# A change to a kernel

A Trainium2 kernel in raw Bass. Each change is traced through the code before it is run; then its result is given, and at the end why.

## The inputs

From the reference program:

~~~python
D_MODEL = 1024
BATCH = 1
SEQ = 2048
DEPTH = 1
DEC_BATCH = 8
DEC_SEQ = 16
PAST_LEN = 1024
CHUNK = 64
N_BAND = 8
A_WIN = N_BAND * CHUNK
D_MIX = D_MODEL
GROUP_W = D_MIX // 4
H_A = 4
DH_A = GROUP_W // H_A
REL_CLIP = 128
H_B = 4
DH_B = GROUP_W // H_B
H_C = 4
P_C = GROUP_W // H_C
G_C = 2
N_C = 128
CONV_C = 4
XBC_W = GROUP_W + 2 * G_C * N_C
G_D = 4
DG_D = GROUP_W // G_D
SPAT = 128
D_FF = ((8 * D_MODEL // 3 + 127) // 128) * 128
CONV_F = 3
IN_SIZES = (GROUP_W, GROUP_W, GROUP_W, GROUP_W, GROUP_W, GROUP_W, GROUP_W, H_B, H_B, GROUP_W, XBC_W, H_C, GROUP_W, GROUP_W)
W_IN_COLS = sum(IN_SIZES)
EPS = 1e-6
NEG = -1e30
kernel_name = 'hybrid_chunk_streaming_encoder_step'
~~~

The reference program's inputs, by name, type and shape:

~~~text
x_prompt: float32 [1, 2048, 1024]
x_sample: float32 [8, 16, 1024]
c_prompt: float32 [1, 1024]
c_sample: float32 [8, 1024]
cache_a_k: float32 [1, 8, 512, 4, 64]
cache_a_v: float32 [1, 8, 512, 4, 64]
state_b_c: float32 [1, 8, 4, 64, 64]
state_b_n: float32 [1, 8, 4, 64]
state_b_m: float32 [1, 8, 4]
state_c_ssm: float32 [1, 8, 4, 64, 128]
state_c_conv: float32 [1, 8, 3, 768]
state_ffn_conv: float32 [1, 8, 2, 2816]
w_ada: float32 [1, 1024, 6144]
b_ada: float32 [1, 6144]
g_norm_mix: float32 [1, 1024]
g_norm_ffn: float32 [1, 1024]
w_in: float32 [1, 1024, 3340]
w_out: float32 [1, 1024, 1024]
a_rel_bias: float32 [1, 4, 257]
b_i_bias: float32 [1, 4]
b_f_bias: float32 [1, 4]
b_norm_g: float32 [1, 256]
c_conv_w: float32 [1, 4, 768]
c_conv_b: float32 [1, 768]
c_dt_bias: float32 [1, 4]
c_a_log: float32 [1, 4]
c_d_skip: float32 [1, 4]
c_norm_g: float32 [1, 256]
d_norm_g: float32 [1, 256]
d_w_s: float32 [1, 4, 128, 128]
d_b_s: float32 [1, 4, 128]
f_w_gate: float32 [1, 1024, 2816]
f_w_up: float32 [1, 1024, 2816]
f_conv_w: float32 [1, 3, 2816]
f_conv_b: float32 [1, 2816]
f_w_down: float32 [1, 2816, 1024]
g_final: float32 [1024]
~~~

## The kernel

This version passes the check below. Parts that the changes do not touch are left out, as marked.

~~~python
from contextlib import ExitStack
import concourse.bass as bass
from concourse import mybir
F32 = mybir.dt.float32
F32R = mybir.dt.float32r
ALU = mybir.AluOpType
ACT = mybir.ActivationFunctionType
AX = mybir.AxisListType.X
P = 128
D = 1024
KD = D // P
SEQ = 2048
NT = SEQ // P
# ... lines 14 to 23 left out
KF = FF // P
# ... lines 25 to 33 left out
class Steps:
    def __init__(self, engine, sem):
        self.engine, self.sem, self.base, self.count, self.per_tile = engine, sem, 0, 0, None
        self.last = None
# ... lines 38 to 57 left out
class Tile:
    def __init__(self, pair, parity):
        self.pair, self.parity = pair, parity
        self.i = pair * 2 + parity
        self.first = isinstance(pair, int) and self.i == 0
        self.done = self.i + 1
    def nth(self, k, per):
        return self.i * per + (k + 1)
def new_pools(nc, ctx, prefix=""):
    def sb(name, shape, dt=F32):
        return ctx.enter_context(nc.sbuf_tensor(prefix + name, list(shape), dt))
    def ps(name, shape, dt=F32):
        return ctx.enter_context(nc.psum_tensor(prefix + name, list(shape), dt))
    return sb, ps
def make_constants(nc, sb, sem):
    c = {
        "ident": sb("ident", [P, P]),
# ... lines 75 to 84 left out
    made, cut = sem("const_made"), sem("const_cut")
# ... lines 86 to 115 left out
def rel_bias_rows(nc, sem, A, S, rev, ext):
# ... lines 117 to 127 left out
    def kept(engine):
# ... lines 129 to 141 left out
TOK_W, CHAN_W = sum(w for _, w in TOK_PIECES), 2 * XW
# ... lines 143 to 145 left out
class TokenWeights:
    def __init__(self, A, sem, raw, w_hi, w_lo):
        self.raw = raw
        self.w_hi, self.w_lo = w_hi, w_lo
        self.view = A["w_in"][0].rearrange("(k p) n -> k p n", p=P)
        self.s_in = [sem(f"w_tok_loaded{k}") for k in range(KD)]
        self.s_hi, self.s_lo = sem("w_tok_hi"), sem("w_tok_lo")
    def load(self, sp, k):
        at = 0
        for first, width in TOK_PIECES:
            sp.dma_start(self.raw[:, k, at:at + width], self.view[k][:, first:first + width]).then_inc(self.s_in[k], 16)
            at += width
    def high(self, nc, act, k):
        act.wait_ge(self.s_in[k], 16 * len(TOK_PIECES))
        nc.scalar.activation(self.w_hi[:, k, 0:TOK_W], self.raw[:, k, 0:TOK_W], ACT.Copy).then_inc(self.s_hi, 1)
    def low(self, nc, dve, k):
        dve.wait_ge(self.s_hi, k + 1)
        nc.vector.tensor_tensor(self.w_lo[:, k, 0:TOK_W], self.raw[:, k, 0:TOK_W],
                                self.w_hi[:, k, 0:TOK_W], ALU.subtract).then_inc(self.s_lo, 1)
def projections(nc, sem, A, O, S, c, keep, par, w_hi, w_lo, cd, w_tok, rel_spread, rel_stored):
    NTT = NT + 1
    ORDER = (3, 0, 1, 2)
# ... lines 168 to 170 left out
    NGR, CU, RING, TW = len(GROUPS), 12, 12, 3 * P
# ... lines 172 to 177 left out
    with ExitStack() as ctx:
        sb, ps = new_pools(nc, ctx, "p_")
# ... lines 180 to 194 left out
        acc = [m1[:, 1536 + n * TW:1536 + (n + 1) * TW] for n in range(2)]
# ... lines 196 to 223 left out
        turned = ps("turned", [P, KD, P])
# ... lines 225 to 383 left out
        def _(act):
# ... lines 385 to 395 left out
            def high(n):
                act.wait_ge(s_ht, n + 1)
                if n >= 2:
                    act.wait_ge(s_u, NUN * (n - 1))
                a.activation(th_hi[n % 2], ht[n % 2], ACT.Copy).then_inc(s_hi, 1)
# ... lines 401 to 559 left out
        def _(dve):
# ... lines 561 to 583 left out
            def low(n):
                dve.wait_ge(s_hi, n + 1)
                v.tensor_tensor(th_lo[n % 2], ht[n % 2], th_hi[n % 2], ALU.subtract).then_inc(s_lo, 1)
# ... lines 587 to 626 left out
            def convolve(g, k):
                m = KX * g + k
                n, at = (P, P) if g == 0 else (TW, 0)
                to, taps = acc[m % 2], par["taps"]
# ... lines 631 to 728 left out
                v.tensor_scalar(diag[:, 0, :], c["ident"][0:G, 0:G], gr[:, R_E, P - 1:P], None, ALU.mult).then_inc(s_gd, 1)
                v.tensor_scalar(diag[:, 1, :], c["ident"][0:G, 0:G], gr[:, R_E + 3, P - 1:P], None, ALU.mult).then_inc(s_gd, 1)
# ... lines 731 to 737 left out
            v.tensor_copy(repeat.rearrange("k (b t) -> k b t", b=NB), spread(c["ident"][0:TS, 0:TS], 1, NB)).then_inc(s_set, 1)
# ... lines 739 to 812 left out
        def _(pe):
            t = nc.tensor
            def turn(n):
                if n:
                    pe.wait_ge(s_xn, n)
                    pe.wait_ge(s_ht, n)
                for k in range(KD):
                    last = t.transpose(turned[:, k, :], xn[n % 2][:, k * P:(k + 1) * P], c["ident"][:])
                last.then_inc(s_t, 1)
# ... lines 822 to 912 left out
            def chan_unit(g, u):
                e, w = CU * g + u, width(g)
                bank = ORDER[u % 4]
# ... lines 916 to 920 left out
                for k in range(KD):
# ... lines 922 to 928 left out
                    hi, lo, dst = hl_hi[:, slot, 0:w], hl_lo[:, slot, 0:w], unit[:, bank, 0:w]
# ... lines 930 to 1011 left out
class Conditioning:
    def __init__(self, nc, ctx):
        sb, _ = new_pools(nc, ctx, "c_")
        self.x0, gate0, self.xn0, gate1 = (sb(n, [P, D]) for n in ("x0", "gate0", "xn0", "gate1"))
        self.gate_rows = [gate0, gate1]
        late0 = sb("late0", [P, 4, 512])
        self.cond_t, self.fold = sb("cond_t", [P, KD, GW_PE]), sb("fold", [P, NS])
        self.g_ffn = sb("g_ffn", [P, KD])
        who0 = sb("to_who0", [P, P])
        sb("pad", [P, TOK_W + 360])
        late1 = sb("late1", [P, 4, 512])
        self.to_who = [who0, sb("to_who1", [P, P])]
        self.w_late = [late0, late1]
        self.mod = late0
        self.bias, self.cond = late1[:, 0:2, :], late1[0:NS, 2:4, :].rearrange("p a n -> p (a n)")
        rel = late0[0:H, 1:4, :].rearrange("p a n -> p (a n)")
        self.rel_ext, self.rel_rev = rel[:, 0:768], rel[:, 768:1025]
        self.g_mix, self.rows = sb("g_mix", [P, KD]), sb("rows", [5 * KX + 2 * KD, P])
        self.ss, self.mean, self.rstd = sb("ss", [P, 1]), sb("mean", [P, 1]), sb("rstd", [P, 1])
        self.w = [sb(f"w_ada{j}", [P, KD, 512]) for j in range(2)]
def modulation(nc, sem, A, S, c, const_program, keep, par, cd, w_in):
    with ExitStack() as ctx:
        _, ps = new_pools(nc, ctx)
# ... lines 1035 to 1137 left out
                    nc.vector.tensor_copy(par["taps"][:].rearrange("p n k -> p (n k)"), rows_ps[:, 0:5 * KX]).then_inc(s_rowsk, 1)
# ... lines 1139 to 1197 left out
def sample_stage(nc, sem, A, O, S, c, par, w_raw, k_turned, w_hi, w_lo, p_stored, m_first):
    NG = NB // 2
    SB = HIST + TS
    with ExitStack() as ctx:
        sb, ps = new_pools(nc, ctx, "s_")
# ... lines 1203 to 1233 left out
        hb, sq, sums = sb("hb", [P, H, DH]), sb("sq", [P, H, DH]), sb("sums", [P, H])
# ... lines 1235 to 1250 left out
        E = {n: sem("s_" + n) for n in names}
# ... lines 1252 to 1642 left out
        def _(dve):
# ... lines 1644 to 1683 left out
            v.tensor_scalar(u_in[:, 1, :], m[0:H, B_Q, 2 * P:3 * P], row_par[:, 2:3], None, ALU.add).then_inc(E["rows_in"], 1)
# ... lines 1685 to 1826 left out
            for k in range(KD - 1, 3, -1):
                dve.wait_ge(E["w_high"], KD - k)
                v.tensor_tensor(w_lo[:, k, :], w_raw[:, k, :], w_hi[:, k, :], ALU.subtract).then_inc(E["w_low"], 1)
def mixers(nc, sem, A, O, S, c, keep, par, w_raw, w_hi, w_lo, m_first, ffn_first):
    NM = NT + 1
# ... lines 1832 to 1834 left out
    with ExitStack() as ctx:
        sb, ps = new_pools(nc, ctx, "m_")
# ... lines 1837 to 1839 left out
        qa, qb = [m_first.qa0, sb("qa1", [P, 2, P])], [m_first.qb0, sb("qb1", [P, 2, P])]
        tok, xc = [m_first.tok0, sb("tok1", [P, T_W])], [m_first.xc0, sb("xc1", [P, KX, P])]
# ... lines 1842 to 1848 stand in the diff
        mask = sb("mask", [P, P])
        kbt, qs = sb("kbt", [P, 2, P]), sb("qs", [P, 2, P])
# ... lines 1851 to 1854 left out
        den, d2, sums, ssb, var, rsb = (sb(n, [P, H]) for n in ("den", "d2", "sums", "ssb", "var", "rsb"))
        hb, sq = sb("hb", [P, H, DH]), sb("sq", [P, H, DH])
        yz, ssc, rsc_m, rsc = sb("yz", [P, GW]), sb("ssc", [P, 1]), sb("rsc_m", [P, 1]), sb("rsc", [P, 1])
        ss2, rs2_m, rs2 = sb("ss2", [P, 1]), sb("rs2_m", [P, 1]), sb("rs2", [P, 1])
        y = [sb(f"y{j}", [P, 3 * GW]) for j in range(2)]
# ... lines 1860 to 1865 stand in the diff
        flat = m[:].rearrange("p b n -> p (b n)")
        B_P, B_PV, B_O, B_G, B_H = 3, 4, 5, 6, 7
        names = """scores odd_tail odd_scores xs_turned y_turned kb_turned cb_done qk_done out_done probs_turned pv_done nums_done ys_done states_ps
            h2_turned xs_kept kb_kept yt_hi yt_lo prob_done prob_kept dec_added dec_exp sq_c sq2 xn2 h2_half max_done weights
            w_out_low gt_made out_read x2_done nums_read yb_var yz_done yb_done yc_done states_done normed ya_high ya_low ya_used masked decayed_c
            q_scaled v1_made v1w_made xdt_made xwl_made rstd_b rstd_c rstd_2 h2_stored finals
            skip_made setup_dve setup_pool dve act pool gate_loaded ssm_turned ssm_kept""".split()
        E = {n: sem("m_" + n) for n in names}
        s_k = [m_first.s_k] + [sem(f"m_k_loaded{j}") for j in range(1, 4)]
        s_q, s_tok, s_xc, s_bc = ([first, sem(f"m_{n}_loaded1")] for first, n in (
# ... lines 1876 to 1892 left out
        def _(sp):
# ... lines 1894 to 1934 left out
            def store_h2(mm):
                rows = slice(SEQ, SEQ + P) if mm == 0 else cols(mm - 1)
                sp.wait_ge(E["h2_half"], 2 * mm + 2)
                sp.dma_start(S["h2t"][:, :, rows], h2[:]).then_inc(E["h2_stored"], 16)
            def load_feed_forward():
                sp.wait_ge(E["h2_stored"], 16 * (NT - 1))
                sp.wait_ge(E["max_done"], H * NT)
                sp.wait_ge(E["scores"], 2 * NT)
                sp.wait_ge(E["odd_scores"], 2 * NT)
                sp.wait_ge(E["pv_done"], 2 * NT)
                sp.wait_ge(E["states_done"], NT)
                sp.wait_ge(E["ys_done"], NT)
                sp.wait_ge(E["yb_done"], NT)
                sp.wait_ge(E["yc_done"], NT)
                sp.wait_ge(E["y_turned"], 2 * NM)
                ffn_first.load(sp)
# ... lines 1951 to 1969 left out
            for n in range(NM + 1):
                if n < NM:
                    if n + 1 < NT:
                        if n == 0:
                            sp.wait_ge(E["y_turned"], 2)
                        load_tok(n + 1)
# ... lines 1976 to 1981 stand in the diff
                    load_q(n + 2)
                    load_xc(n + 2)
                    load_bc(n + 2)
# ... lines 1985 to 1991 stand in the diff
                if 1 <= n and n + 1 < NM:
                    load_x(n + 1)
        def stored(engine):
            engine.wait_ge(E["finals"], 16 * (2 * H + 1))
            engine.wait_ge(s_x2[0], 16 * (NM // 2 + 1))
            engine.wait_ge(s_x2[1], 16 * (NM // 2))
            engine.wait_ge(E["h2_stored"], 16 * NM)
        @block.tensor
        def _(pe):
# ... lines 2001 to 2013 left out
            def scores(i, a):
                nk = blocks(i)
                first = (i - nk + 1) * P
# ... lines 2017 to 2058 left out
            def turn_y(mm, half_):
                s = slot_of_tile(mm)
                if half_ == 0:
# ... lines 2062 to 2067 left out
                    bank, src = B_P, [y[s][:, 2 * GW:2 * GW + P], y[s][:, 2 * GW + P:3 * GW],
                                      tok[s][:, T_YD:T_YD + P], tok[s][:, T_YD + P:T_W]]
                else:
# ... lines 2071 to 2076 left out
                    bank, src = B_G, [y[s][:, k * P:(k + 1) * P] for k in range(4)]
# ... lines 2078 to 2193 left out
            for n in range(NM + 1):
# ... lines 2195 to 2208 left out
                    out_part(o, 0, range(0, 3))
                if on:
# ... lines 2211 to 2216 stand in the diff
                    scores(i, 1)
                    turn_probs(i, 1)
# ... lines 2219 to 2240 left out
        def _(act):
# ... lines 2242 to 2280 left out
            for n in range(NM + 1):
                i, o, q = n if n < NT else None, n if n < NM else None, n - 1 if n else None
# ... lines 2283 to 2287 left out
                        act.wait_ge(E["xwl_made"], i)
                    a.activation(xs_b[:], m[:, B_G, :], ACT.Copy).then_inc(E["xs_kept"], 1)
# ... lines 2290 to 2295 stand in the diff
                    probs(i, 0)
                if o is not None:
# ... lines 2298 to 2300 left out
                if o is not None:
                    yt_high(o, 1)
# ... lines 2303 to 2308 stand in the diff
                    keep_half(q, 0)
                if on:
# ... lines 2311 to 2384 left out
        def _(dve):
# ... lines 2386 to 2442 left out
                v.tensor_tensor(prod[:, cs], m[:, B_O, :], gate[:, cs], ALU.mult).then_inc(E["out_read"], 1)
# ... lines 2444 to 2513 left out
                v.tensor_scalar(skip[:, g, :], c["ident"][:], skip_col[:, g:g + 1], None, ALU.mult).then_inc(E["skip_made"], 1)
# ... lines 2515 to 2518 left out
            for k in range(2):
                v.tensor_tensor(w_lo[:, k, :], w_raw[:, k, :], w_hi[:, k, :], ALU.subtract).then_inc(E["w_out_low"], 1)
            add_columns(0)
            for k in range(2, 4):
                v.tensor_tensor(w_lo[:, k, :], w_raw[:, k, :], w_hi[:, k, :], ALU.subtract).then_inc(E["w_out_low"], 1)
            for n in range(NM + 1):
# ... lines 2525 to 2545 left out
                if on:
                    largest(i, 2)
# ... lines 2548 to 2553 stand in the diff
                    normalise_b(i)
                    gated_c(i)
                    finish_b(i)
                    finish_c(i)
                    next_states(i)
                    if i + 1 < NT:
# ... lines 2560 to 2565 stand in the diff
class MixerFirst:
    def __init__(self, nc, ctx, sem):
        sb, _ = new_pools(nc, ctx, "m_")
        self.band = sb("band", [P, H, BAND])
        self.bc0, self.tok0, self.xc0, self.inter0 = (
            sb("bc0", [P, 12, P]), sb("tok0", [P, T_W]), sb("xc0", [P, KX, P]), sb("inter0", [P, 2, P]))
        self.qa0, self.qb0 = sb("qa0", [P, 2, P]), sb("qb0", [P, 2, P])
        self.k_t = sb("k_t", [P, 2, SEQ])
        self.words = H * BAND + 12 * P + T_W + KX * P + 3 * 2 * P + 2 * SEQ
        self.names = [f"m_{n}_first" for n in ("band", "bc", "tok", "xc", "q", "k")]
        self.s_band, self.s_bc, self.s_tok, self.s_xc, self.s_q, self.s_k = (sem(name) for name in self.names)
# ... lines 2577 to 2589 left out
MAXT, HALF = 768, 384
BLK = 4 * P
def feed_forward_tiles(nc, ctx):
    sb, _ = new_pools(nc, ctx)
    F = {}
    def tile(name, shape, dt=F32, n=None):
        F[name] = sb("f_" + name, shape, dt) if n is None else [sb(f"f_{name}{j}", shape, dt) for j in range(n)]
    tile("h_hi", [P, 7, 4, HALF], F32R)
    for name in ("w_hi", "w_lo"):
        tile(name, [P, 7 * BLK], F32R)
    sb("f_space", [P, 40])
# ... lines 2601 to 2606 stand in the diff
    tile("y", [P, D])
    tile("xr", [P, D], n=2)
    tile("gate", [P, 2, D])
    with ExitStack() as overlaid:
        late, _ = new_pools(nc, overlaid)
# ... lines 2612 to 2620 stand in the diff
    F["raw_g"], F["raw_u"] = [None, None], [None, None]
    for j in range(2):
        F["raw_g"][j], F["raw_u"][j] = sb(f"f_raw_g{j}", [P, D]), sb(f"f_raw_u{j}", [P, D])
        if j == 0:
            with ExitStack() as overlaid:
                first, _ = new_pools(nc, overlaid)
                F["t2_first"] = first("f_t2_first", [P, 4, HALF])
    tile("tail", [P, KF, 18])
    tile("hist", [P, KF, 16])
    tile("taps", [P, KF, 4])
    tile("sum", [P, 4, BLK])
    tile("h_lo", [P, 7, 4, HALF], F32R)
# ... lines 2633 to 2635 left out
    tile("ss", [P, 4])
    tile("mid", [P, MAXT], n=2)
    tile("g_fin", [P, D])
# ... lines 2639 to 2655 stand in the diff
        sp.dma_start(F["rows_in"][:], A["state_ffn_conv"][0].rearrange("b j n -> (b j) n")).then_inc(self.hist, 16)
        for j in range(3):
# ... lines 2658 to 2663 stand in the diff
P1, P2, P6, P5, P7, P3, P4 = range(1, 8)
NP = len(PRODUCTS)
def feed_forward(nc, sem, A, O, S, c, F, ffn_first, m_stored):
    with ExitStack() as ctx:
        _, ps = new_pools(nc, ctx)
# ... lines 2669 to 2673 left out
        h_hi, h_lo, w_hi, w_lo, raw_g, raw_u, sums, part, mid, mid_raw = (
            F[n] for n in ("h_hi", "h_lo", "w_hi", "w_lo", "raw_g", "raw_u", "sum", "part", "mid", "mid_raw"))
        g_buf, g_s, conv, gate_on, taps, tap, tail, hist = (
            F[n] for n in ("g_buf", "g_s", "conv", "gate_on", "taps", "tap", "tail", "hist"))
        xr, ffn_gate, y, prod, g_fin, ss, mean, rstd = (
            F[n] for n in ("xr", "gate", "y", "prod", "g_fin", "ss", "mean", "rstd"))
        h_first, t1_first, t2_first, rows_in, rows_out, tap_rows = (
# ... lines 2681 to 2686 left out
        raw_far = [sums[:].rearrange("p s c -> p (s c)")[:, j * D:(j + 1) * D] for j in range(2)]
        ml_raw = [raw_u[b // 2][:, b % 2 * LW:(b % 2 + 1) * LW] for b in range(NB4)]
        h_flat = [h[:].rearrange("p o k t -> p (o k t)") for h in (h_hi, h_lo)]
        wl_hi, wl_lo = ([h[:, b * D:(b + 1) * D] for b in range(NB4)] for h in h_flat)
        ml_hi, ml_lo = ([h[:, NB4 * D + b * LW:NB4 * D + (b + 1) * LW] for b in range(NB4)] for h in h_flat)
        JOINT = KF - NB4
        acc = ps("acc_ps", [P, 4, 2, 512])
        bank = [(acc[:, 0, 0], acc[:, 0, 1], acc[:, 1, 0]), (acc[:, 1, 1], acc[:, 2, 0], acc[:, 2, 1])]
# ... lines 2695 to 2704 stand in the diff
        s_tap, s_tap0, s_conv, s_on, s_mid = (sem("ff_" + n) for n in ("tap", "tap0", "conv", "gate_on", "mid"))
        s_mst = [sem(f"mid_stored{j}") for j in range(2)]
        s_tld, s_tadd, s_thi, s_tlo = sem("h2_pair_loaded"), sem("h2_sums"), sem("h2_hi"), sem("h2_lo")
        s_draw, s_mraw, s_dhi, s_dlo, s_dused = ([sem(f"down_{n}{j}") for j in range(2)] for n in (
            "raw", "mid_raw", "hi", "lo", "used"))
        s_mhi, s_mlo = sem("mid_hi_done"), sem("mid_lo_done")
        s_far, s_near = [sem(f"w_far_loaded{j}") for j in range(2)], [sem(f"w_near_loaded{j}") for j in range(2)]
        s_lmraw = [sem(f"last_mid_loaded{b}") for b in range(NB4)]
        s_lhi, s_llo, s_lmhi, s_lmlo, s_lused = (sem("last_" + n) for n in ("w_hi", "w_lo", "mid_hi", "mid_lo", "used"))
# ... lines 2714 to 2720 stand in the diff
        s_tout = sem("tail_stored")
        wg = A["f_w_gate"][0].rearrange("(k p) (f c) -> f p k c", p=P, c=P)
# ... lines 2723 to 2725 left out
        first_tile = [sum(n_tiles[:s]) for s in range(NSP)]
# ... lines 2727 to 2752 left out
        def _(sp):
# ... lines 2754 to 2762 left out
            def store_sums(f):
                for g in (2, 3):
                    sp.wait_ge(s_lo[g], f + 1)
                    for n, w in enumerate((w_hi, w_lo)):
                        sp.dma_start(sums_at(f, 2 * n + g - 2), group(w, g).bitcast(F32)).then_inc(s_sst[g - 2], 16)
            def load_sums(s, f, first=False):
                n = f + s * KF
                for g, free in ((2, P5), (3, P3)):
# ... lines 2771 to 2774 left out
                    else:
                        sp.wait_ge(s_prod, n * NP - NP + free)
# ... lines 2777 to 2785 left out
            def load_dn(s, a, q, j):
# ... lines 2787 to 2789 left out
                if opening:
                    sp.wait_ge(s_lo[4], KF * s + KF - 1 + j)
# ... lines 2792 to 2837 left out
            def unit(s, q, j):
                f = q * 2 + j
                static = isinstance(f, int)
                if static and f >= KF - 2:
                    load_dn(s, 0, 0, f - (KF - 2))
                else:
                    sp.wait_ge(s_lo[4], f + (s * KF + 1))
                    load_raw(s, q + 1, j)
                if not (static and f == KF - 1):
                    if s == 0:
                        store_sums(f + 1)
                    else:
                        load_sums(s, f + 1)
# ... lines 2851 to 2857 stand in the diff
                    for j in range(2):
                        sp.wait_ge(s_dlo[j], s * NPASS * QF)
                        load_raw(s, 0, j)
                    load_sums(s, 0, True)
                for f in range(6):
# ... lines 2863 to 2865 left out
                    if s == 0 and f == 0:
                        m_stored(sp)
                        sp.wait_ge(s_h0lo, 7)
# ... lines 2869 to 2877 left out
                for a in range(NPASS):
# ... lines 2879 to 2900 left out
                    lo, hi = static_until(s, a)
# ... lines 2902 to 2917 left out
            for half in range(2):
                cs = slice(half * 512, half * 512 + 512)
                sp.wait_ge(s_ly, half + 1)
                sp.dma_start(O["y_sample"].rearrange("b t d -> (b t) d")[:, cs], prod[1][:, cs]).then_inc(s_store, 16)
# ... lines 2922 to 2924 left out
        def _(pe):
            t = nc.tensor
            def unit(s, q, j):
                f = q * 2 + j
                n, w = f + s * KF, half_of(s)
                static = isinstance(f, int)
                for order, (b, slot, op) in enumerate(PRODUCTS):
                    which = order + 1
                    if which == P1:
                        pe.wait_ge(s_lo[1], n + 1)
# ... lines 2935 to 2944 left out
                    elif which in (P6, P5):
                        if which == P6:
                            if s:
                                pe.wait_ge(s_sld[0], n * 32 + (32 - 32 * KF))
                            else:
                                pe.wait_ge(s_lo[2], n + 1)
# ... lines 2951 to 2953 left out
                    elif which == P7:
                        if s:
                            pe.wait_ge(s_sld[1], n * 32 + (32 - 32 * KF))
                        else:
                            pe.wait_ge(s_lo[3], n + 1)
                        pe.wait_ge(s_u2, n + 1)
                    elif which == P3:
                        pe.wait_ge(s_p5, n + 1)
                    else:
                        pe.wait_ge(s_lo[4], n + 1)
# ... lines 2964 to 2969 stand in the diff
                        t.matmul(dst, hi, h_hi[:, op, k, 0:w], start=(opening and k == 0), stop=False, skip_group_check=True)
                        t.matmul(dst, hi, h_lo[:, op, k, 0:w], start=False, stop=False, skip_group_check=True)
                        last = t.matmul(dst, lo, h_hi[:, op, k, 0:w], start=False, stop=(k == 3), skip_group_check=True)
                    last.then_inc(s_prod, 1)
            def down_step(s, a, q, j):
# ... lines 2975 to 2977 left out
                for n, i in enumerate(tiles_of(s, a)):
                    k = i - first_tile[s]
                    pair = pair_of[k]
                    if start:
                        if a == 0:
# ... lines 2983 to 2988 left out
                            else:
                                pe.wait_ge(s_hk, 1)
# ... lines 2991 to 3027 left out
            def turn_tail(r, ready):
                if ready:
                    pe.wait_ge(*ready)
                for f in range(4 * r, min(4 * r + 4, KF)):
# ... lines 3032 to 3042 stand in the diff
                with pe.Fori(3, QF - 1) as q:
                    unit(s, q, 0)
# ... lines 3045 to 3047 left out
                for a in range(NPASS):
# ... lines 3049 to 3059 left out
                    lo, hi = static_until(s, a)
# ... lines 3061 to 3068 left out
        def _(act):
            a_ = nc.scalar
            def high(s, q, j, g, opening=False):
                f = q * 2 + j
                n = f + s * KF
                if g in (1, 4):
                    act.wait_ge((s_rg if g == 1 else s_ru)[j], q * 16 + (16 * QF * s + 16))
                else:
                    act.wait_ge(s_sum, n * 4 + (2 if g == 2 else 4))
                if not opening:
                    act.wait_ge(s_prod, n * NP - NP + {1: P2, 2: P5, 3: P3, 4: P4}[g])
                    if g in (2, 3):
                        act.wait_ge(s_sst[g - 2], n * 32)
                elif s and g == 1:
                    act.wait_ge(s_dused[0], s * NPASS * QF)
                a_.activation(group(w_hi, g), raw_group(g, j), ACT.Copy).then_inc(s_hi[g], 1)
            def copy_tap(f):
                a_.activation(tap[:], at_f(taps, f), ACT.Copy).then_inc(s_tap, 1)
            def unit(s, q, j):
                f = q * 2 + j
                n, w, static = f + s * KF, half_of(s), isinstance(f, int)
                very_first, final = static and n == 0, static and f == KF - 1
                A_, _, C_ = bank[j]
                act.wait_ge(s_prod, n * NP + P1)
# ... lines 3093 to 3101 left out
                act.wait_ge(s_prod, n * NP + P6)
# ... lines 3103 to 3107 left out
                act.wait_ge(s_prod, n * NP + P5)
# ... lines 3109 to 3118 left out
                else:
                    act.wait_ge(s_prod, n * NP + P3)
# ... lines 3121 to 3143 left out
            def down_high(s, a, q, j):
                d = down_unit(s, a, q)
                act.wait_ge(s_draw[j], d * 16 + 16)
                if a == 0 and isinstance(q, int) and q == 0:
                    act.wait_ge(s_prod, (KF * (s + 1) - 1) * NP + (P2, P5)[j])
# ... lines 3149 to 3152 left out
                a_.activation(d_hi[j], raw_g[j][:], ACT.Copy).then_inc(s_dhi[j], 1)
            def keep_mid(s, a, q, j):
                w = len(tiles_of(s, a)) * P
                act.wait_ge(s_mraw[j], down_unit(s, a, q) * 16 + 16)
                if a == 0 and isinstance(q, int) and q == 0:
                    act.wait_ge(s_prod, (KF * (s + 1) - 1) * NP + P3)
# ... lines 3159 to 3185 left out
            def squares(i):
                act.wait_ge(s_x3, i + 1)
                a_.activation(prod[i % 2][:], xr[i % 2][:], ACT.Square, accum_out=ss[:, i % 2:i % 2 + 1]).then_inc(s_ss, 1)
# ... lines 3189 to 3194 left out
            def first_high(op, src):
                a_.activation(h_hi[:, op], src, ACT.Copy).then_inc(s_h0hi, 1)
            def first_middle():
# ... lines 3198 to 3215 stand in the diff
            for s in range(NSP):
                for f in range(6):
# ... lines 3218 to 3224 left out
                for a in range(NPASS):
# ... lines 3226 to 3243 left out
                    lo, hi = static_until(s, a)
# ... lines 3245 to 3258 left out
            for half in range(2):
                cs = slice(half * 512, half * 512 + 512)
                act.wait_ge(s_lx3, half + 1)
                a_.activation(prod[0][:, cs], xr[0][:, cs], ACT.Square, accum_out=ss[:, 2 + half:3 + half]).then_inc(s_lss, 1)
# ... lines 3263 to 3275 left out
        def _(dve):
            v = nc.vector
            own = Steps(dve, s_dve)
            def low(s, q, j, g):
                n = q * 2 + j + s * KF
                dve.wait_ge(s_hi[g], n + 1)
                v.tensor_tensor(group(w_lo, g), raw_group(g, j), group(w_hi, g), ALU.subtract).then_inc(s_lo[g], 1)
            def add_weights(q, j, which):
                n = q * 2 + j
                a11, a12, a21, a22 = raw_g[j][:, 0:BLK], raw_g[j][:, BLK:], raw_u[j][:, 0:BLK], raw_u[j][:, BLK:]
                s2, s1, s3, s4 = (sums[:, m, :] for m in range(4))
                if which == 0:
                    dve.wait_ge(s_ru[j], q * 16 + 16)
                    v.tensor_tensor(s1, a21, a22, ALU.add).then_inc(s_sum, 1)
                    dve.wait_ge(s_rg[j], q * 16 + 16)
                    dve.wait_ge(s_sum, n * 4 + 1)
                    v.tensor_tensor(s2, s1, a11, ALU.subtract).then_inc(s_sum, 1)
                else:
                    v.tensor_tensor(s3, a11, a21, ALU.subtract).then_inc(s_sum, 1)
                    dve.wait_ge(s_sum, n * 4 + 3)
                    v.tensor_tensor(s4, a12, s2, ALU.subtract).then_inc(s_sum, 1)
            def sum_22(n, w, a_bank):
                if not (isinstance(n, int) and n == 0):
                    dve.wait_ge(s_mid, n)
                dve.wait_ge(s_prod, n * NP + P7)
                dve.wait_ge(s_p5, n + 1)
                v.tensor_tensor(part[:, 3, 0:w], a_bank[:, 0:w], part[:, 2, 0:w], ALU.add).then_inc(s_c22, 1)
            def unit(s, q, j):
                f = q * 2 + j
                n, w, static = f + s * KF, half_of(s), isinstance(f, int)
# ... lines 3306 to 3381 left out
            def pair_step(s, k, part_):
# ... lines 3383 to 3387 left out
                b11, b12, b21, b22 = (t_raw[:, m * h:(m + 1) * h] for m in range(4))
                t2, t1, t3, t4 = (part[:, m, 0:h] for m in range(4))
                if part_ == 0:
                    dve.wait_ge(s_tld, k * 32 + (128 * s + 32))
                    v.tensor_tensor(t1, b12, b11, ALU.subtract).then_inc(s_tadd, 1)
                    v.tensor_tensor(t3, b22, b12, ALU.subtract).then_inc(s_tadd, 1)
                elif part_ == 1:
                    dve.wait_ge(s_tadd, k * 4 + (16 * s + 2))
                    v.tensor_tensor(t2, b22, t1, ALU.subtract).then_inc(s_tadd, 1)
                    dve.wait_ge(s_tadd, k * 4 + (16 * s + 3))
                    v.tensor_tensor(t4, b21, t2, ALU.subtract).then_inc(s_tadd, 1)
# ... lines 3399 to 3403 left out
                else:
                    dve.wait_ge(s_thi, k * 2 + (8 * s + 2))
                    v.tensor_tensor(at_k(h_lo, 3, 7), part[:, :, 0:h], at_k(h_hi, 3, 7), ALU.subtract).then_inc(s_tlo, 1)
# ... lines 3407 to 3423 left out
            def residual(i):
                dve.wait_ge(s_read, i + 1)
                dve.wait_ge(s_xr[i % 2], 16 * (i // 2 + 1))
                v.tensor_tensor(xr[i % 2][:], xr[i % 2][:], prod[i % 2][:], ALU.add).then_inc(s_x3, 1)
# ... lines 3428 to 3457 left out
            def last_half(half):
# ... lines 3459 to 3463 left out
                v.tensor_tensor(prod[0][:, cs], acc[:, pair_of[TP + 1], half, :], ffn_gate[:, 1, cs], ALU.mult).then_inc(s_lread, 1)
                dve.wait_ge(s_lread, half + 1)
                v.tensor_tensor(xr[0][:, cs], xr[0][:, cs], prod[0][:, cs], ALU.add).then_inc(s_lx3, 1)
            def finish_halves():
                dve.wait_ge(s_lss, 1)
                v.tensor_scalar(mean[:, 0:1], ss[:, 2:3], 1.0 / D, EPS, ALU.mult, ALU.add).then_inc(s_lmean, 1)
                dve.wait_ge(s_lss, 2)
                dve.wait_ge(s_lmean, 1)
                v.scalar_tensor_tensor(mean[:, 0:1], ss[:, 3:4], 1.0 / D, mean[:, 0:1], ALU.mult, ALU.add).then_inc(s_lmean, 1)
                dve.wait_ge(s_rstd, NT + 1)
                for half in range(2):
                    cs = slice(half * 512, half * 512 + 512)
                    v.scalar_tensor_tensor(prod[1][:, cs], xr[0][:, cs], rstd[:, 0:1], g_fin[:, cs], ALU.mult, ALU.mult
                                           ).then_inc(s_ly, 1)
            def keep_tail(r):
                dve.wait_ge(s_tail, r + 1)
                w = min(4, KF - 4 * r) * P
                v.tensor_copy(rows_out[:, r * 512:r * 512 + w], acc[0:18, (0, 3)[r % 4 // 2], r % 2, 0:w]).then_inc(s_tk, 1)
            def first_low(order, op, src):
# ... lines 3483 to 3507 stand in the diff
            low(0, 0, 0, 3)
            for s in range(NSP):
# ... lines 3510 to 3524 left out
                for a in range(NPASS):
# ... lines 3526 to 3551 left out
                    lo, hi = static_until(s, a)
# ... lines 3553 to 3596 left out
def kernel_body(nc, A, O):
    with ExitStack() as ctx:
        sb, _ = new_pools(nc, ctx)
        sem = Semaphores(nc)
        T = SEQ + P
        S = {name: nc.dram_tensor("scratch_" + name, shape, F32, kind="Internal").ap() for name, shape in {
            "ht": (P, KD, T), "tok": (T, T_W), "v": (T, GW), "qa": (P, 2, T), "ka": (P, 2, T), "qb": (P, 2, T),
            "xc": (P, KX, T), "y_s": (P, 3 * GW), "bc": (NT, 4, H, P), "mix_gate": (P, 2, D),
            "h2t": (P, KD, T), "x2": (T, D), "mid": (P, KF, T), "sums": (KF, P, 4 * D), "ffn_gate": (P, 2, D), "rel_row": (H, 768), "rel": (H, P, 768)}.items()}
        c, const_program = make_constants(nc, sb, sem)
        sem.constants_cut = sem["const_cut"]
        keep = {name: sb(name, [P, KD, 1 + NB]) for name in ("mix_scale", "mix_shift", "ffn_scale", "ffn_shift")}
        with ExitStack() as overlaid:
            F = feed_forward_tiles(nc, overlaid)
        with ExitStack() as first:
            sb1, _ = new_pools(nc, first)
            par = params(nc, sem, sb1)
            with ExitStack() as second:
# ... lines 3615 to 3618 left out
                w_hi, w_lo = (sb2(f"w_in_{n}", [P, KD, TOK_W], F32R) for n in ("hi", "lo"))
                with ExitStack() as overlaid:
                    cd = Conditioning(nc, overlaid)
                w_tok = TokenWeights(A, sem, w_raw, w_hi, w_lo)
                rel_spread, rel_stored = modulation(nc, sem, A, S, c, const_program, keep, par, cd, w_tok)
                p_stored = projections(nc, sem, A, O, S, c, keep, par, w_hi, w_lo, cd, w_tok, rel_spread, rel_stored)
            sem.give_back(but=("p_xc_stored0", "p_xc_stored1", "p_copies"))
            with ExitStack() as overlaid:
                sb3, _ = new_pools(nc, overlaid)
                k_rows, k_turned = sb3("sample_k", [P, KD, D]), sb3("sample_k_turned", [P, KD, D])
            w_out_lo, w_out_hi = (sb1(f"w_out_{n}", [P, KD, D], F32R) for n in ("lo", "hi"))
            with ExitStack() as overlaid:
# ... lines 3631 to 3637 stand in the diff
class Semaphores:
    def __init__(self, nc):
        self.nc, self.made, self.group = nc, {}, []
    def give_back(self, but=()):
        kept = [self.made[name] for name in but]
        self.nc.clear_and_free_semaphores([s for s in self.group if not any(s is k for k in kept)])
        self.nc.all_engine_barrier()
        self.group = kept
    def __call__(self, name):
        assert name not in self.made, name
        self.made[name] = self.nc.alloc_semaphore(name=name)
# ... lines 3649 to 3667 left out
    arrays, A = {}, {}
# ... lines 3669 to 3674 left out
        A[name] = nc.dram_tensor(f"in_{name}", a.shape, F32, kind="ExternalInput").ap()
# ... lines 3676 to 3679 left out
~~~

## The check

Each version is built for the chip and then run in the instruction-level simulator with its race detector on. The run must end, and the outputs must be finite and agree with the reference within bounds. A version can fail by a data race, a semaphore race, a deadlock, NaN or inf, wrong values, a read of memory that it has not written, or a refusal by the build. The simulator fills memory that was never written with NaN and refuses most reads of bytes that still belong to an earlier tile.

## Change 1, to the kernel above

~~~diff
--- before.py
+++ after.py
@@ -1842,7 +1842,6 @@
         bc, inter = [m_first.bc0, sb("bc1", [P, 12, P])], [m_first.inter0, sb("inter1", [P, 2, P])]
         band, k_t = m_first.band, m_first.k_t
         gate, skip = sb("gate", [P, D]), sb("skip", [P, 2, P])
-        prod = sb("prod", [P, D])
         score = [sb(f"score{j}", [P, BAND]) for j in range(2)]
         prob_t = [sb(f"prob_t{j}", [P, BAND]) for j in range(2)]
         nmax, total, inv = sb("nmax", [P, H]), sb("total", [P, H]), sb("inv", [P, H])
@@ -1860,6 +1859,7 @@
         yt_hi, yt_lo = sb("yt_hi", [P, KD, P], F32R), sb("yt_lo", [P, KD, P], F32R)
         hst = sb("hst", [P, H, DH])
         dec_c = sb("dec_c", [P, 2, NT])
+        prod = sb("prod", [P, D])
         xr, h2 = [sb(f"xr{j}", [P, D]) for j in range(2)], sb("h2", [P, KD, P])
         wt, cst = sb("wt", [P, H, P]), sb("cst", [P, 2, W1])
         m = ps("m_ps", [P, 8, 512])
@@ -1976,6 +1976,8 @@
                 if n == 0:
                     sp.wait_ge(E["out_read"], 2)
                     sp.dma_start(gate[:], S["mix_gate"][:, 0, :]).then_inc(E["gate_loaded"], 16)
+                if n == NT:
+                    load_feed_forward()
                 if n >= 1:
                     store_h2(n - 1)
                 if n + 2 < NT:
@@ -1985,7 +1987,6 @@
                 if 1 <= n and n + 1 < NT:
                     load_v(n + 1)
                 if n == NT:
-                    load_feed_forward()
                     store_states()
                 if n < NM:
                     store_x(n)
@@ -2211,6 +2212,9 @@
                     turn_probs(i, 0)
                 if o is not None:
                     out_part(o, 0, range(3, 5))
+                if q == NT:
+                    pe.wait_ge(E["out_read"], 2 * NM)
+                    ffn_first.turn(pe, m[:, B_O, :])
                 if q is not None:
                     turn_h2(q, 0)
                 if on:
@@ -2290,6 +2294,8 @@
                 if q is not None:
                     act.wait_ge(E["x2_done"], 2 * q + 2)
                     a.activation(prod[:], xr[q % 2][:], ACT.Square, accum_out=ss2[:]).then_inc(E["sq2"], 1)
+                if q == NT:
+                    ffn_first.high_b11(act)
                 if on:
                     act.wait_ge(E["kb_turned"], i + 1)
                     a.activation(kbt[:], m[:, B_H, 0:2 * P].rearrange("p (a t) -> p a t", a=2), ACT.Copy).then_inc(E["kb_kept"], 1)
@@ -2303,6 +2309,8 @@
                 if q is not None:
                     act.wait_ge(E["rstd_2"], q + 1)
                     a.activation(prod[:], xr[q % 2][:], ACT.Copy, scale=rs2[:, 0:1]).then_inc(E["xn2"], 1)
+                if q == NT:
+                    ffn_first.high_w1(act)
                 if on:
                     keep_probs(i, 0)
                 if q:
@@ -2548,6 +2556,8 @@
                     largest(i, 3)
                 if o is not None:
                     gated(o, 0)
+                if o == NT:
+                    ffn_first.sum_t1(dve)
                 if on:
                     normalise_a(i, 2)
                     normalise_a(i, 3)
@@ -2560,6 +2570,8 @@
                         add_columns(i + 1)
                 if o is not None:
                     gated(o, 1)
+                if o == NT:
+                    ffn_first.sums_and_low(dve)
                 if on:
                     ya_low(i)
         return stored
@@ -2601,6 +2613,7 @@
     with ExitStack() as overlaid:
         first, _ = new_pools(nc, overlaid)
         F["h_first"] = first("f_h_first", [P, KD, MAXT])
+        F["t1_first"] = first("f_t1_first", [P, 4, HALF])
         F["rows_in"] = first("f_rows_in", [16, FF])
         F["tap_rows"] = first("f_tap_rows", [4 * KF, P])
     tile("prod", [P, D], n=2)
@@ -2612,9 +2625,6 @@
         F["rows_out"] = late("f_rows_out", [18, FF])
     tile("g_buf", [P, 2 + MAXT])
     tile("g_s", [P, NB, 2 + TS])
-    with ExitStack() as overlaid:
-        first, _ = new_pools(nc, overlaid)
-        F["t1_first"] = first("f_t1_first", [P, 4, HALF])
     tile("conv", [P, MAXT])
     tile("gate_on", [P, MAXT])
     tile("part", [P, 4, HALF])
@@ -2639,17 +2649,22 @@
     tile("mid_raw", [P, HALF], n=2)
     return F
 class FirstLoads:
-    def __init__(self, A, S, F, sem):
-        self.A, self.S, self.F = A, S, F
+    def __init__(self, nc, A, S, F, c, sem):
+        self.nc, self.A, self.S, self.F, self.c = nc, A, S, F, c
         self.names = [f"h2_first_loaded{n}" for n in range(4)] + ["raw_g_loaded0", "raw_g_loaded1", "raw_u_loaded0",
-                                                                  "raw_u_loaded1", "ff_history", "ff_taps"]
+                                                                  "raw_u_loaded1", "ff_history", "ff_taps", "hist_turned",
+                                                                  "h_first_hi", "h_first_lo", "h_first_sums", "w_sums",
+                                                                  "w1_hi", "w1_lo"]
         made = [sem(name) for name in self.names]
-        self.h2, self.raw_g, self.raw_u, self.hist, self.taps = made[0:4], made[4:6], made[6:8], made[8], made[9]
+        self.h2, self.raw_g, self.raw_u = made[0:4], made[4:6], made[6:8]
+        self.hist, self.taps, self.turned, self.hi, self.lo, self.t, self.sums, self.w1_hi, self.w1_lo = made[8:]
+        h = F["h_first"]
+        self.b11, self.b12, self.b21, self.b22 = (h[:, k:k + 4, at:at + HALF] for k, at in ((0, 0), (0, HALF), (4, 0), (4, HALF)))
     def load(self, sp):
         A, F = self.A, self.F
         for n, (k, at) in enumerate(((0, 0), (0, HALF), (4, 0), (4, HALF))):
             sp.dma_start(F["h_first"][:, k:k + 4, at:at + HALF], self.S["h2t"][:, k:k + 4, at:at + HALF]).then_inc(self.h2[n], 16)
-            if n == 0:
+            if n == 1:
                 for raw, s_raw, name in ((F["raw_g"], self.raw_g, "f_w_gate"), (F["raw_u"], self.raw_u, "f_w_up")):
                     sp.dma_start(raw[0][:].rearrange("p (k c) -> p k c", k=KD),
                                  A[name][0].rearrange("(k p) (f c) -> f p k c", p=P, c=P)[0]).then_inc(s_raw[0], 16)
@@ -2658,6 +2673,39 @@
             sp.dma_start(F["tap_rows"][j * KF:(j + 1) * KF], A["f_conv_w"][0, j].rearrange("(f p) -> f p", p=P)
                          ).then_inc(self.taps, 16)
         sp.dma_start(F["tap_rows"][3 * KF:4 * KF], A["f_conv_b"][0].rearrange("(f p) -> f p", p=P)).then_inc(self.taps, 16)
+    def turn(self, pe, bank):
+        t, ident = self.nc.tensor, self.c["ident"]
+        pe.wait_ge(self.hist, 16)
+        pe.wait_ge(self.taps, 16 * 4)
+        for f in range(KF):
+            t.transpose(bank[:, f * 16:(f + 1) * 16], self.F["rows_in"][:, f * P:(f + 1) * P], ident[0:16, 0:16])
+        t.transpose(bank[:, KF * 16:KF * 20], self.F["tap_rows"][:], ident[0:4 * KF, 0:4 * KF]).then_inc(self.turned, 1)
+    def sum_t1(self, dve):
+        dve.wait_ge(self.h2[0], 16)
+        dve.wait_ge(self.h2[1], 16)
+        self.nc.vector.tensor_tensor(self.F["t1_first"][:], self.b12, self.b11, ALU.subtract).then_inc(self.t, 1)
+    def sums_and_low(self, dve):
+        v, F = self.nc.vector, self.F
+        raw_g, raw_u, sums = F["raw_g"][0], F["raw_u"][0], F["sum"]
+        dve.wait_ge(self.raw_u[0], 16)
+        v.tensor_tensor(sums[:, 1], raw_u[:, 0:BLK], raw_u[:, BLK:], ALU.add).then_inc(self.sums, 1)
+        dve.wait_ge(self.raw_g[0], 16)
+        dve.wait_ge(self.sums, 1)
+        v.tensor_tensor(sums[:, 0], sums[:, 1], raw_g[:, 0:BLK], ALU.subtract).then_inc(self.sums, 1)
+        dve.wait_ge(self.h2[3], 16)
+        dve.wait_ge(self.t, 1)
+        v.tensor_tensor(F["t2_first"][:], self.b22, F["t1_first"][:], ALU.subtract).then_inc(self.t, 1)
+        dve.wait_ge(self.hi, 1)
+        v.tensor_tensor(F["h_lo"][:, B11], self.b11, F["h_hi"][:, B11], ALU.subtract).then_inc(self.lo, 1)
+        dve.wait_ge(self.w1_hi, 1)
+        v.tensor_tensor(F["w_lo"][:, 0:2 * BLK], raw_g[:], F["w_hi"][:, 0:2 * BLK], ALU.subtract).then_inc(self.w1_lo, 1)
+        v.tensor_tensor(self.b12, self.b22, self.b12, ALU.subtract).then_inc(self.t, 1)
+    def high_b11(self, act):
+        act.wait_ge(self.h2[0], 16)
+        self.nc.scalar.activation(self.F["h_hi"][:, B11], self.b11, ACT.Copy).then_inc(self.hi, 1)
+    def high_w1(self, act):
+        act.wait_ge(self.raw_g[0], 16)
+        self.nc.scalar.activation(self.F["w_hi"][:, 0:2 * BLK], self.F["raw_g"][0][:], ACT.Copy).then_inc(self.w1_hi, 1)
 B11, B21, B22, T2, T1, T3, T4 = range(7)
 W_A11, W_A12, W_S2, W_S1, W_S3, W_S4, W_A22 = range(7)
 PRODUCTS = ((0, W_A11, B11), (1, W_A12, B21), (0, W_S2, T2), (2, W_S1, T1), (0, W_S3, T3), (2, W_S4, B22), (0, W_A22, T4))
@@ -2695,10 +2743,10 @@
         pair_of = [2, 3, 0, 1, 2, 3]
         s_par = sem("ff_params")
         s_hist, s_taps, s_h2f, s_rg, s_ru = ffn_first.hist, ffn_first.taps, ffn_first.h2, ffn_first.raw_g, ffn_first.raw_u
-        s_h0hi, s_h0lo, s_t0 = sem("h_first_hi"), sem("h_first_lo"), sem("h_first_sums")
-        s_hi = {g: sem(f"w{g}_hi") for g in (1, 2, 3, 4)}
-        s_lo = {g: sem(f"w{g}_lo") for g in (1, 2, 3, 4)}
-        s_sum, s_prod = sem("w_sums"), sem("products")
+        s_h0hi, s_h0lo, s_t0 = ffn_first.hi, ffn_first.lo, ffn_first.t
+        s_hi = {1: ffn_first.w1_hi, **{g: sem(f"w{g}_hi") for g in (2, 3, 4)}}
+        s_lo = {1: ffn_first.w1_lo, **{g: sem(f"w{g}_lo") for g in (2, 3, 4)}}
+        s_sum, s_prod = ffn_first.sums, sem("products")
         s_sst, s_sld = [sem(f"w{g}_sums_stored") for g in (2, 3)], [sem(f"w{g}_sums_loaded") for g in (2, 3)]
         s_p1, s_u2, s_p5 = sem("p1_kept"), sem("u2_kept"), sem("p5_kept")
         s_c11, s_c12, s_c22 = sem("c11_done"), sem("c12_done"), sem("c22_done")
@@ -2714,7 +2762,7 @@
         s_down, s_half, s_lread, s_lx3, s_lss, s_lmean, s_ly = (sem("last_" + n) for n in (
             "down_tiles", "down_halves", "half_read", "x3", "squares", "mean", "y"))
         s_xr = [sem(f"xr_loaded{j}") for j in range(2)]
-        s_ht, s_hk = sem("hist_turned"), sem("hist_kept")
+        s_ht, s_hk = ffn_first.turned, sem("hist_kept")
         s_x3, s_ss, s_mean, s_rstd, s_y = sem("x3_done"), sem("ff_squares"), sem("ff_mean"), sem("ff_rstd"), sem("y_done")
         s_read = sem("down_read")
         s_dve, s_store, s_tail, s_tk = sem("ff_dve"), sem("y_stored"), sem("tail_turned"), sem("tail_kept")
@@ -2851,7 +2899,7 @@
                 store_mid(s, q, j)
             for s in range(NSP):
                 if s == 0:
-                    sp.wait_ge(s_t0, 3)
+                    sp.wait_ge(s_t0, 4)
                     load_raw(0, 0, 1)
                     store_sums(0)
                 else:
@@ -2964,6 +3012,8 @@
                         pe.wait_ge(s_c22, n + 1)
                     if static and s == 0 and f == 0:
                         pe.wait_ge(s_h0lo, which)
+                    elif static and s == 0 and f == 1 and which == P5:
+                        pe.wait_ge(s_hk, 1)
                     opening, dst = which in (P1, P2, P5), bank[j][b][:, 0:w]
                     for k in range(4):
                         hi, lo = (x[:, slot * BLK + k * P:slot * BLK + (k + 1) * P] for x in (w_hi, w_lo))
@@ -3032,11 +3082,6 @@
                     last = t.transpose(acc[0:18, (0, 3)[r % 4 // 2], r % 2, f % 4 * P:(f % 4 + 1) * P], tail[:, f, :],
                                        c["ident"][:])
                 last.then_inc(s_tail, 1)
-            pe.wait_ge(s_hist, 16)
-            pe.wait_ge(s_taps, 16 * 4)
-            for f in range(KF):
-                t.transpose(acc[:, 3, 0, f * 16:(f + 1) * 16], rows_in[:, f * P:(f + 1) * P], c["ident"][0:16, 0:16])
-            t.transpose(acc[:, 3, 0, KF * 16:KF * 20], tap_rows[:], c["ident"][0:4 * KF, 0:4 * KF]).then_inc(s_ht, 1)
             for s in range(NSP):
                 for f in range(6):
                     unit(s, f // 2, f % 2)
@@ -3198,18 +3243,16 @@
                 act.wait_ge(s_t0, 2)
                 first_high(T2, t2_first[:])
                 first_high(T1, t1_first[:])
-                act.wait_ge(s_t0, 4)
+                act.wait_ge(s_t0, 3)
                 first_high(T3, h_first[:, 0:4, HALF:MAXT])
                 high(0, 0, 0, 3, True)
             def first_end():
                 first_high(B22, h_first[:, 4:8, HALF:MAXT])
+                act.wait_ge(s_t0, 4)
                 first_high(T4, h_first[:, 4:8, 0:HALF])
                 high(0, 0, 0, 4, True)
                 act.wait_ge(s_hk, 1)
                 copy_tap(0)
-            act.wait_ge(s_h2f[0], 16)
-            first_high(B11, h_first[:, 0:4, 0:HALF])
-            high(0, 0, 0, 1, True)
             act.wait_ge(s_h2f[2], 16)
             first_high(B21, h_first[:, 4:8, 0:HALF])
             high(0, 0, 0, 2, True)
@@ -3483,25 +3526,15 @@
                 dve.wait_ge(s_h0hi, order)
                 v.tensor_tensor(h_lo[:, op], src, h_hi[:, op], ALU.subtract).then_inc(s_h0lo, 1)
             b11, b12, b21, b22 = (h_first[:, k:k + 4, at:at + HALF] for k, at in ((0, 0), (0, HALF), (4, 0), (4, HALF)))
-            add_weights(0, 0, 0)
-            first_low(1, B11, b11)
-            low(0, 0, 0, 1)
             first_low(2, B21, b21)
-            dve.wait_ge(s_ht, 1)
-            dve.wait_ge(s_h2f[1], 16)
-            v.tensor_tensor(t1_first[:], b12, b11, ALU.subtract).then_inc(s_t0, 1)
-            dve.wait_ge(s_h2f[3], 16)
-            dve.wait_ge(s_t0, 1)
-            v.tensor_tensor(t2_first[:], b22, t1_first[:], ALU.subtract).then_inc(s_t0, 1)
             low(0, 0, 0, 2)
             first_low(3, T2, t2_first[:])
-            dve.wait_ge(s_t0, 2)
+            first_low(4, T1, t1_first[:])
             v.tensor_tensor(b21, b21, t2_first[:], ALU.subtract).then_inc(s_t0, 1)
-            v.tensor_tensor(b12, b22, b12, ALU.subtract).then_inc(s_t0, 1)
-            first_low(4, T1, t1_first[:])
             add_weights(0, 0, 1)
-            v.tensor_copy(hist[:], acc[:, 3, 0, 0:KF * 16].rearrange("p (f n) -> p f n", f=KF))
-            v.tensor_copy(taps[:], acc[:, 3, 0, KF * 16:KF * 20].rearrange("p (j f) -> p f j", j=4)).then_inc(s_hk, 1)
+            dve.wait_ge(s_ht, 1)
+            v.tensor_copy(hist[:], acc[:, 2, 1, 0:KF * 16].rearrange("p (f n) -> p f n", f=KF))
+            v.tensor_copy(taps[:], acc[:, 2, 1, KF * 16:KF * 20].rearrange("p (j f) -> p f j", j=4)).then_inc(s_hk, 1)
             own(v.memset(g_buf[:, 0:2], 0.0))
             dve.wait_ge(s_hk, 1)
             first_low(5, T3, b12)
@@ -3631,7 +3664,7 @@
                 m_first = MixerFirst(nc, overlaid, sem)
             sample_stage(nc, sem, A, O, S, c, par, k_rows, k_turned, w_out_hi, w_out_lo, p_stored, m_first)
             sem.give_back(but=m_first.names)
-            ffn_first = FirstLoads(A, S, F, sem)
+            ffn_first = FirstLoads(nc, A, S, F, c, sem)
             m_stored = mixers(nc, sem, A, O, S, c, keep, par, k_rows, w_out_hi, w_out_lo, m_first, ffn_first)
         sem.give_back(but=("m_finals", "m_h2_stored", "m_x2_stored0", "m_x2_stored1", *ffn_first.names))
         feed_forward(nc, sem, A, O, S, c, F, ffn_first, m_stored)
~~~

### Trace

1. Hunks in order.
 - Mixer `prod` moves from after `skip` to after `dec_c`, so the tiles between slide down 1024 words.
 - SP calls `load_feed_forward()` at n == NT before `store_h2`.
 - PE at q == NT turns `rows_in` and `tap_rows` into `m[:, B_O, :]`.
 - ACT at q == NT adds `high_b11` and `high_w1`.
 - DVE at o == NT adds `sum_t1` and `sums_and_low`.
 - `t1_first` moves behind `h_first`; `rows_in` and `tap_rows` slide up 1536 words.
 - `FirstLoads` gains seven semaphores and five methods; raw loads move to n == 1.
 - `feed_forward` takes those semaphores. SP waits `s_t0` 4, PE adds an `s_hk` wait, and the start of PE, ACT and DVE shrinks. The tap and history read goes from `acc[:, 3, 0]` to `acc[:, 2, 1]`.

2. Names. The list holds 4 + 4 + 2 + 1 + 6 = 17 names. `made[8:]` has nine, matching hist, taps, turned, hi, lo, t, sums, w1_hi, w1_lo in order. `s_hi` and `s_lo` now create only 2, 3 and 4, so the name assertion is not hit. `B11`, `BLK` and `KF` are module names resolved at call time. `ffn_first.names` is kept over `give_back`, so the counts survive. The step closes there.

3. SP at n == NT, with NT = 16 and NM = 17. Trips 1 to 15 issued `store_h2(0)` to `store_h2(14)`, 15 stores. `sp.wait_ge(E["h2_stored"], 16 * (NT - 1))` is 240, exactly those 15. The Trainium skill's DMA page warns that two DMAs sharing a count can fill it early; here no sixteenth store has been issued at this point. `h_first` reads token columns 0 to 767, from tiles mm 1 to 6, all landed.

4. Can SP hang there? `y_turned` must reach 34, so PE must turn tile 16. The output matmuls of o = 16 need those columns, and DVE's `sum_t1` stands after `gated(16, 0)`, which reads those products. SP's waits are therefore met before DVE blocks on `self.h2[0]` and `self.h2[1]`. The other listed waits count trips up to 15.

5. DVE at the end of trip 16 waits `self.hi` 1 and `self.w1_hi` 1, while ACT gives both in trip 17 (q = 16). `high_b11` needs `x2_done` 34, incremented from `gated(16, 1)` at the latest, before `sums_and_low`. `high_w1` follows `act.wait_ge(E["rstd_2"], q + 1)`, that is 17. Does DVE itself make that root in trip 17? If so, DVE waits for ACT and ACT for DVE, for ever. The lines producing `rstd_2` are left out. `setup_pool` and `pool` in `names` suggest a third engine has mixer work, but nothing printed assigns the root. This remains an open risk.

6. Is the output weight memory free when the new writes land? F begins where `par` and the output weights begin. `h_hi` has 10752 words, `w_hi` and `w_lo` 3584 each, over `par` and 16384 words of output weights. `high_b11` comes after `x2_done` 34, hence after DVE read the last products and after PE finished its matmuls. `w_hi` and `w_lo` come later still. Any late reader of `par` would be in left-out lines; the feed-forward modulation uses `keep`, which is separate.

7. Offsets past `f_space`: `h_first` 0–6144, `t1_first` 6144–7680, `rows_in` 7680–10496 (FF = 2816), `tap_rows` to 10624. Over the same words lie `prod` 2048, `y` 1024, `xr` 2048, `gate` 2048 (to 7168), `g_buf` 770, `g_s` 144, `conv` 768, `gate_on` 768, `part` to about 11160.
 - `t1_first` now meets `gate` and `g_buf`. The memset of `g_buf[:, 0:2]` follows `first_low(4, T1, t1_first[:])`, which waits for ACT's read, and the `s_sum` 3 wait in `add_weights(0, 0, 1)` between them covers DVE's own read.
 - SP's `s_h0lo` 7 wait covers both `T1` reads for loads issued after it; the exact gate load is left out.
 - `rows_in` now reaches under `part`. Writers of `part` follow a product, and PE completes matmuls in program order after the transposes.

8. `sum` and `h_lo[:, B11]` lie beyond the raw tiles, over what appear to be mixer `gate`, `skip`, `score`, `prob_t` and neighbours. ACT's last writes to `prod` happen in trip 17, so old `prod` there would have raced; it now stands near `xr`. `gate` was last read by DVE in `gated(16, 1)`, and the score tiles are dead by SP's waits, which DVE inherits through `h2`. Exact addresses need left-out sizes.

9. Sum counts. In the mixers t becomes 1 (T1), 2 (T2), 3 (T3 in `b12`). The later b21 line gives 4. ACT waits 2 for T2 and T1, 3 for T3, 4 for T4. DVE's removed `s_t0` 2 is replaced by `first_low(3)`, whose `s_h0hi` 3 needs ACT's wait of 2. `s_sum` is 2 from the mixers and reaches 4 in `add_weights(0, 0, 1)`. `s_h0lo` is 1 from the mixers and then 2 onward. Every count agrees.

10. SP `load_raw(0, 0, 1)` overwrites `t2_first`. The fourth t comes after `first_low(3)` and after the b21 read of `t2_first`, and ACT's read precedes them. That use is ordered.

11. PSUM. `B_O = 5`, and `acc[:, 2, 1]` is bank 2·2 + 1 = 5 if both 8-bank tensors start at bank 0, which two full-size allocations must. The 440 columns fit 512. PE waits `out_read` 34 first, so DVE is out of the bank. The next writer is `bank[1][2]`, P5 of f = 1, held by `elif ... f == 1 and which == P5: pe.wait_ge(s_hk, 1)`. `hist` and `taps` are read after `s_ht` 1, so no collision remains.

12. Does that read break the ownership rule? The bytes were written through `m_ps` and are read through `acc_ps`, which never wrote them itself. They are written, finite and ordered by `s_ht`. If the simulator judges by handle instead of by bytes, the read is refused. The printed lines do not decide how raw tensors are tagged, so this is the second open risk.

13. Operand rules. The new ACT and DVE operations in the mixers touch SBUF only, the splits into `h_hi`, `w_hi`, `h_lo` and `w_lo` with F32R outputs as the former `first_high` and `low` calls had. Transposes write PSUM from SBUF with identities of 16 and 88 rows. `raw_g` has 1024 columns, equal to `w_hi[:, 0:2 * BLK]`. Shapes match.

14. Weighing: all printed counts, overlays and banks agree. The riskiest new access is DVE's read of `acc[:, 2, 1]`, closed for order by `dve.wait_ge(s_ht, 1)` and for overwriting by the `s_hk` wait. The handle question and the unseen maker of `rstd_2` stay as doubts, neither shown by a printed line. The forecast is a pass with moderate confidence.

Verdict before the run: it passes the check (chance of passing: 60 in 100).

### Result

The version read memory that it had not written, or went out of bounds.

~~~text
RuntimeError: Attempt to read data for psum tensor acc_ps (id: 11) accessed memory that's potentially conflicting with
  - m_m_ps (line 70, 
~~~

## Trying a fix

Step 12 found it. The refused tensor `acc_ps` (id: 11) is DVE's view `acc[:, 2, 1]`; `m_m_ps` owns those bank 5 bytes through PE's transposes. The message is cut after "(line 70, ". Both copies, `hist` and `taps`, must read through the writing tensor's view.

~~~diff
--- before.py
+++ after.py
@@ -2675,4 +2675,5 @@
         sp.dma_start(F["tap_rows"][3 * KF:4 * KF], A["f_conv_b"][0].rearrange("(f p) -> f p", p=P)).then_inc(self.taps, 16)
     def turn(self, pe, bank):
+        self.bank = bank
         t, ident = self.nc.tensor, self.c["ident"]
         pe.wait_ge(self.hist, 16)
@@ -3534,6 +3535,6 @@
             add_weights(0, 0, 1)
             dve.wait_ge(s_ht, 1)
-            v.tensor_copy(hist[:], acc[:, 2, 1, 0:KF * 16].rearrange("p (f n) -> p f n", f=KF))
-            v.tensor_copy(taps[:], acc[:, 2, 1, KF * 16:KF * 20].rearrange("p (j f) -> p f j", j=4)).then_inc(s_hk, 1)
+            v.tensor_copy(hist[:], ffn_first.bank[:, 0:KF * 16].rearrange("p (f n) -> p f n", f=KF))
+            v.tensor_copy(taps[:], ffn_first.bank[:, KF * 16:KF * 20].rearrange("p (j f) -> p f j", j=4)).then_inc(s_hk, 1)
             own(v.memset(g_buf[:, 0:2], 0.0))
             dve.wait_ge(s_hk, 1)
~~~

Both reads now name the tensor that wrote the 440 columns, after `s_ht` 1, and the first `acc_ps` write to bank 5 still waits for `s_hk` 1. No count or space changes. The risk is that a view kept past its pool is refused, or that ownership changes for more than the bytes written. The SBUF tiles in `F` are also used after their pools close, which favours a pass. A later overlay fault may still be hidden. Chance of passing: 74 in 100.

The patched version passed the check.

The run confirms that the bytes may be read through a view of the tensor that wrote them, even one kept past its pool, a point the forecast left open. The patch emits the same copies of the same bytes at the same place and adds no order, so it quiets an ownership check; it was not run on a chip. It gives up no part of the change. Copies placed in `mixers`, while `m_ps` is open, would also read through the writing tensor, but `hist` and `taps` would then be written earlier, over bytes that mixer tiles may still use; the lines that would decide it are partly left out.

## Why change 1 failed

The deciding rule is in the stated check: it "refuses most reads of bytes that still belong to an earlier tile". A semaphore orders such a read but transfers no ownership. In the passing kernel the transposes wrote `acc[:, 3, 0, ...]`, the same tensor that the copies read.

A chip would likely not be harmed (not run): the Trainium skill's PSUM page says that nothing resets PSUM data within a process, the transposes had put the values there, `s_ht` ordered the copy, and `s_hk` held P5 of f = 1, the next feed-forward write to bank 5.

The trace in hindsight. Step 12 reached the exact access and left it open as a risk: "The printed lines do not decide how raw tensors are tagged". The stated check points to the answer, since step 12 itself noted that `acc_ps` "never wrote them itself". The forecast of a pass took being written, finite and ordered as enough. Step 14 repeats the error with "neither shown by a printed line", and calls the read "closed for order" by `dve.wait_ge(s_ht, 1)`, which gives no ownership.

Step 5's possible deadlock over `rstd_2` is not a fault: the patched version keeps the DVE waits on `self.hi` and `self.w1_hi`, and ends. Recounted, the bank number, the 440 columns, the 15 stores and the semaphore counts hold.

To carry over. When a producer is moved into an earlier phase, check that each reader left behind uses the tensor that wrote the bytes; under this check, equal PSUM addresses and a correct semaphore do not carry data from one tensor to a later one.
